# A change to a kernel

A Trainium2 kernel in raw Bass. Each change is traced through the code before it is run; then its result is given, and at the end why.

## The inputs

From the reference program:

~~~python
D_MODEL = 1024
BATCH = 1
SEQ = 2048
DEPTH = 2
GRID_W = 64
CTX_LEN = 256
D_MIX = 1024
FOUR_GROUPS = 4
FOUR_DIM = 64
D_FOUR = FOUR_GROUPS * FOUR_DIM
NA_HEADS = 6
NA_HEAD_DIM = 64
D_NA = NA_HEADS * NA_HEAD_DIM
NA_KH = 8
NA_KW = 16
GLA_HEADS = 4
GLA_DK = 48
GLA_DV = 96
D_GLA_K = GLA_HEADS * GLA_DK
D_GLA_V = GLA_HEADS * GLA_DV
GLA_RANK = 16
GLA_TAU = 16.0
GLA_CHUNK = 64
ROPE_BASE = 10000.0
EPS = 1e-6
IN_SIZES = (D_FOUR, D_FOUR, D_NA, D_NA, D_NA, D_NA, D_GLA_K, D_GLA_K, D_GLA_V, D_GLA_V, GLA_RANK, GLA_RANK)
D_IN = sum(IN_SIZES)
IN_SPLITS = tuple(int(s) for s in np.cumsum(IN_SIZES)[:-1])
_first_inputs = first_inputs
_narrow_inputs = first_inputs
DEPTH_2 = 1
N_HEADS = 8
HEAD_DIM = 64
ATTN_WIDTH = N_HEADS * HEAD_DIM
DILATIONS = ((128, 1), (512, 4), (2048, 16))
BLK = 128
ROPE_THETA = 10000.0
GMLP_GROUPS = 4
GMLP_WIDTH = D_MODEL // 2
GMLP_GROUP_DIM = GMLP_WIDTH // GMLP_GROUPS
CHUNK = 128
IN_COLS = 4 * ATTN_WIDTH + 3 * GMLP_WIDTH
def setup_inputs(seed=0):
    out = dict(first_inputs(seed))
    for name, value in second_inputs(seed + 1).items():
        if name != "x":
            out[name + "_2"] = value
    return out
def setup_inputs(seed=0):
    import zlib
    import numpy as np
    out = dict(_drawn_inputs(seed))
    spreads = {}
    factors = {'ctx': 3.016,
     'q_norm_2': 8.0,
     'k_norm_2': 8.0,
     'ln_v_g_2': 5.587,
     'ln_v_b_2': 6.109,
     'b_spatial_2': 2.918,
     'g_ple_2': 2.861,
     'b_ple_gate_2': 2.991}
    for name, (base, spread) in spreads.items():
        noise = np.random.default_rng([zlib.crc32(name.encode()), seed]).standard_normal(out[name].shape)
        drawn = base * np.exp(spread * noise) if base else spread * noise
        out[name] = __import__('jax').numpy.asarray(drawn.astype(out[name].dtype))
    for name, factor in factors.items():
        out[name] = (out[name] * factor).astype(out[name].dtype)
    return out
~~~

## The kernel

This version passes the check below. Parts that the changes do not touch are left out, as marked.

~~~python
import math
import numpy as np
import concourse.bass as bass
from concourse import mybir
from contextlib import contextmanager
F32 = mybir.dt.float32
F32R = mybir.dt.float32r
I32 = mybir.dt.int32
ALU = mybir.AluOpType
ACT = mybir.ActivationFunctionType
AX = mybir.AxisListType
D = 1024
# ... lines 13 to 68 left out
    def load(self, sp, h):
        g, t = h // 2, 4 * (h // 2 % 4) + 2 * (h % 2)
        if self.stored:
            self.stored.normed(sp, 2 * h)
            self.stored.normed(sp, 2 * h + 1)
        sp.dma_start(self.xb[h % 3], self.src(g).rearrange("(t p) d -> p t d", p=128)[:, t:t + 2, :]).then_inc(self.x_in[h % 3], 16)
    def squares(self, act, h, out):
        act.wait_ge(self.x_in[h % 3], 16 * (h // 3 + 1))
        for t in range(2):
            act.activation(out[:, :], self.xb[h % 3][:, t, :], ACT.Square, accum_out=self.ss[:, h % 2, t:t + 1])
            act.drain()
        act.activation(self.ss[:, h % 2, 2:4], self.ss[:, h % 2, 0:2], ACT.Sqrt, scale=1.0 / D, bias=self.eps[:, 0:1]).then_inc(self.ss_ok, 1)
    def norm(self, dve, h):
        nc, ss = self.nc, self.ss
        dve.wait_ge(self.ss_ok, h + 1)
        nc.vector.reciprocal(ss[:, h % 2, 2:4], ss[:, h % 2, 2:4])
        dve.drain()
        for t in range(2):
            last = nc.vector.tensor_scalar(self.xb[h % 3][:, t, :], self.xb[h % 3][:, t, :], ss[:, h % 2, 2 + t:3 + t], None, ALU.mult)
        last.then_inc(self.xn_ok, 1)
def ada_phase(nc, io, keep, tokens):
    with phase(nc, "ada") as P:
        cs = keep["cs"]
        wk = [P.sb(f"w{k}", [128, 2 * D]) for k in range(KC)]
        cw = P.sb("cw", [128, KC, 32])
        brow = P.sb("brow", [128, 512])
        arow = P.sb("arow", [128, 512])
        nw = P.sb("nw", [128, KC])
        acc = P.ps("acc")
        tp = P.ps("tp")
        sq = P.ps("sq", (128, 1024))
        w_in = [P.sem(f"w_in{k}") for k in range(KC)]
# ... lines 101 to 107 stand in the diff
                for k in range(KC):
                    sp.dma_start(wk[k][:, :], wv[0:1, k, :, 0:2 * D].rearrange("a p n -> p (a n)")).then_inc(w_in[k], 16)
                    if k in (4, 6):
                        tokens.load(sp, k // 2 - 2)
                sp.wait_ge(bz_ok, 1)
                for n in range(4):
                    for r in range(2):
                        sp.dma_start(brow[32 * n + r:32 * n + r + 1, :], io["b_ada"][0:1, n * 512:(n + 1) * 512]).then_inc(b_in, 16)
                sp.dma_start(nw[:, :], io["norm_wT"][0:1, :, :].rearrange("a p k -> p (a k)")).then_inc(b_in, 16)
            @block.gpsimd
            def _(pool):
                nc.gpsimd.memset(cw[:, :, :], 0.0).then_inc(z_ok, 1)
                nc.gpsimd.memset(brow[:, :], 0.0).then_inc(bz_ok, 1)
            @block.scalar
            def _(act):
                act.wait_ge(c_in, 16)
                act.activation(cs[:, :, :], cs[:, :, :], ACT.Silu)
                act.drain()
                act.wait_ge(z_ok, 1)
                act.activation(cw[:, :, 0:2], cs[:, :, :], ACT.Copy).then_inc(c_ok, 1)
                for h in range(2):
                    tokens.squares(act, h, sq)
            @block.tensor
            def _(pe):
                pe.wait_ge(c_ok, 1)
                for k in range(KC):
                    pe.wait_ge(w_in[k], 16)
                    for n in range(4):
                        last = nc.tensor.matmul(acc[32 * n:32 * n + 32, :], cw[:, k, :], wk[k][:, n * 512:(n + 1) * 512],
                                                start=(k == 0), stop=(k == KC - 1))
                last.then_inc(mm_ok, 1)
                pe.wait_ge(rows_ok, 1)
# ... lines 140 to 378 left out
            act.activation(self.hT.hi[:, 2 * kk:2 * kk + 2, self.cols(h)], self.tm[1 + kk // 2], ACT.Copy).then_inc(self.hi_act, 1)
    def pool(self, pool, h):
        for kk in (1, 2, 3):
            if kk == 2:
                pool.wait_ge(self.hi_dve, h + 1)
            else:
                pool.wait_ge(self.hi_act, 2 * h + kk // 2 + 1)
            k2 = slice(2 * kk, 2 * kk + 2)
            self.nc.gpsimd.tensor_tensor(self.hT.lo[:, k2, self.cols(h)], self.tm[0 if kk == 2 else 1 + kk // 2],
                                         self.hT.hi[:, k2, self.cols(h)].bitcast(F32), ALU.subtract).then_inc(self.lo_ok, 1)
    def done(self, eng):
        eng.wait_ge(self.tp_ok, 4 * self.NH)
        eng.wait_ge(self.lo_ok, 3 * self.NH)
def norm_project_cm(P, nc, tokens, hT, ident, scale_of, shift_of, normed, ahead, w, dst, ends, area, rotation, mod=None):
    NC, NH = len(ends), LT // 256
    pair = [(c, a, min(a + 512, ends[c])) for a in range(0, LT, 512) for c in (0, 1) if a < ends[c]]
    blocks = pair + [(c, a, min(a + 512, ends[c])) for c in range(2, NC) for a in range(0, ends[c], 512)]
    used = [[n for n, x in enumerate(blocks) if x[0] == c] for c in range(NC)]
    first, last_use = [u[0] for u in used], [u[-1] for u in used]
    reach = [max(x[2] for x in blocks[:n + 1]) // 256 for n in range(len(blocks))]
    tokens.xb.append(area[1][:, 0:2 * D].rearrange("p (t d) -> p t d", t=2))
    xb, x_in, xn_ok = tokens.xb, tokens.x_in, tokens.xn_ok
    tm = [area[1][:, 2 * D + 512 * j:2 * D + 512 * (j + 1)].rearrange("p (k t) -> p k t", k=2) for j in range(3)]
    raw = [P.sb(f"raw{j}", [128, KC, 128]) for j in range(2)]
    wb = [Split(P.sb, f"wb{j}", [128, KC, 128]) for j in range(2)]
    zo = [P.sb(f"zo{j}", [128, 512]) for j in range(4)]
    tp = [P.ps(f"ntp{b}") for b in range(2)]
    acc = [P.ps(f"acc{b}") for b in range(4)]
    w_in = [P.sem(f"w_in{j}") for j in range(2)]
    z_out = [P.sem(f"z_out{j}") for j in range(4)]
    tp_ok, tp_dve, tp_act = [P.sem(n) for n in ("tp_ok", "tp_dve", "tp_act")]
    first_ok, hi_dve, hi_act, lo_ok = [P.sem(n) for n in ("first_ok", "hi_dve", "hi_act", "lo_ok")]
# ... lines 411 to 417 stand in the diff
                if h >= 3:
                    sp.wait_ge(tp_ok, 4 * (h - 2))
                tokens.load(sp, h)
            def load(c):
                if c >= 2:
                    sp.wait_ge(w_ok, c - 1)
                sp.dma_start(raw[c % 2][:, :, :], w(c)).then_inc(w_in[c % 2], 16)
            if normed:
                rows(0)
                rows(1)
            load(0)
            rows(2)
            load(1)
            rows(3)
            def store(n):
                c, a, b = blocks[n]
                if n in rotation.at:
                    sp.wait_ge(rotation.rot_ok, rotation.at[n] + 1)
                else:
                    sp.wait_ge(ev_act if n % 2 else ev_dve, n // 2 + 1)
                sp.dma_start(dst(c, a, b), zo[n % 4][:, 0:b - a]).then_inc(z_out[n % 4], 16)
            for n, (c, a, b) in enumerate(blocks):
                if n + 4 < NH:
                    rows(n + 4)
                if n == 3:
                    load(2)
                elif n == first[c] and c >= 2 and c + 1 < NC:
                    load(c + 1)
                elif n == first[c] and c + 1 == NC:
                    sp.wait_ge(rotation.rot_ok, len(rotation.at))
                    ahead(sp)
                if n == NH - 1:
# ... lines 450 to 652 left out
        g, s = self.g[:, 0:w], self.s[:, 0:w]
        act.wait_ge(self.g_mm, u // 4 + 1)
        if u:
            act.wait_ge(self.b_out, 16 * u)
        act.activation(g, self.bank[u % 4][:, 0:w], ACT.Identity, bias=self.ba[:, 2 * d + hh:2 * d + hh + 1]).then_inc(self.g_ev, 1)
        act.drain()
        act.activation(s, g, ACT.Abs)
        act.drain()
        act.activation(s, s, ACT.Exp, scale=-1.0)
        act.drain()
        act.activation(s, s, ACT.Ln, bias=1.0).then_inc(self.ln_ok, 1)
    def dve(self, dve, u):
        hh, d, a, w = self.place(u)
        g, s, nc = self.g[:, 0:w], self.s[:, 0:w], self.nc
        dve.wait_ge(self.ln_ok, u + 1)
        nc.vector.scalar_tensor_tensor(s, g, 0.0, s, ALU.min, ALU.subtract)
        dve.drain()
        if d == 0:
            nc.vector.tensor_tensor_scan(g, self.start[:, 0:w], s, 0.0, ALU.mult, ALU.add).then_inc(self.b_ok, 1)
        else:
            nc.vector.tensor_tensor_scan(g[:, ::-1], self.start[:, 0:w], s[:, ::-1], 0.0, ALU.mult, ALU.add).then_inc(self.b_ok, 1)
    def finished(self, sp):
        sp.wait_ge(self.b_out, 16 * 20)
def project_tm(P, nc, hT, first, w, dst, widths, funcs, tiles, heads=None, spatial=None, decays=None, turn=None):
    n_chunks, width = len(funcs), max(widths)
    at = [sum(tiles[:c]) for c in range(n_chunks + 1)]
    raw, w_in = first.raw, first.w_in
    wb = Split(P.sb, "tw", [128, KC, width])
    zo = [P.sb(f"tz{j}", [128, width]) for j in range(3)]
    acc = [P.ps(f"tacc{b}") for b in range(3)]
    k_used = P.sem("k_used")
    hi_ok, lo_dve, lo_pool = P.sem("hi_ok"), P.sem("lo_dve"), P.sem("lo_pool")
# ... lines 685 to 691 stand in the diff
                turn.load(sp, 0)
                first.load(sp)
                turn.load(sp, 1)
                heads.load(sp)
            if decays:
                decays.load(sp)
            def load(c):
                sp.wait_ge(lo_dve, KC // 2 * c)
                sp.wait_ge(lo_pool, KC // 2 * c)
                sp.dma_start(raw[:, :, 0:widths[c]], w(c)).then_inc(w_in, 16)
            for c in range(n_chunks):
                if c + 1 < n_chunks:
                    load(c + 1)
                if turn and c == 1:
                    turn.done(sp)
                    spatial.load(sp)
                for t in range(tiles[c]):
                    n = at[c] + t
                    if turn and c == 0 and t % 2 == 0 and t // 2 + 2 < turn.NH:
                        turn.load(sp, t // 2 + 2)
                    if decays and n - 2 in decays.at:
                        decays.store(sp, decays.at[n - 2])
                    if n in units:
                        heads.finished(sp, units[n])
                    elif spatial and c == n_chunks - 1:
                        spatial.finished(sp, t)
                    else:
                        sp.wait_ge(ev, n + 1)
                    sp.dma_start(dst(c, t), zo[n % 3][:, 0:widths[c]]).then_inc(z_out[n % 3], 16)
            total = at[n_chunks]
            for j in range(3):
                sp.wait_ge(z_out[j], 16 * ((total + 2 - j) // 3))
# ... lines 724 to 859 left out
        self.last = last
# ... lines 861 to 923 left out
            at = 512 + LC if h % 2 else 512 - w.width
            last = eng.tensor_tensor(grid(self.table[y % 2][:, h // 2, at:at + w.width]), self.near[:, h, a:a + w.nr, b:b + w.nc],
                                     grid(self.mask[:, 0:w.width]), ALU.add)
        last.then_inc(self.table_ok, 1)
    def bias(self, nc, dve):
        nc.vector.memset(self.table[0][:, :, 512:512 + LC], 0.0)
        dve.wait_ge(self.lines_in, 16 * 6)
        dve.wait_ge(self.near_in, 16 * NA_H * QR)
        self.build(dve, 0)
def fourier_phase(nc, l, io, keep, na):
    with phase(nc, f"four{l}") as P:
        dch = P.sb("dch", [128, 2, 2, 256])
        wf = P.sb("wf", [128, 2, 256])
        w2 = P.sb("w2", [128, 2, 512])
        fx = P.sb("fx", [128, 2, LT])
        d1 = P.sb("d1", [128, N2, 3, 128])
        d2 = P.sb("d2", [128, 2, 128])
        dc = P.sb("dc", [128, 2, 2, 256])
        NAB = N2 if na.last else N2 + 2
        LF = LX if na.last else LT
        ab = P.sb("ab", [128, N2 + 2, 512])
        yo = [P.sb(f"yo{j}", [128, 512]) for j in range(4)]
        fo = P.sb("fo", [128, NX, 256])
        acc = [P.ps(f"acc{b}") for b in range(6)]
        fx_in, w_in, d1_in, d2_in, w2_mm, w2_ok, ab_mm, ab_dve, ab_act, y_mm, y_ev, o_mm, o_ev = [P.sem(s) for s in (
            "fx_in", "w_in", "d1_in", "d2_in", "w2_mm", "w2_ok", "ab_mm", "ab_dve", "ab_act", "y_mm", "y_ev",
            "o_mm", "o_ev")]
        y_out = [P.sem(f"y_out{j}") for j in range(4)]
        yi_in = [[P.sem(f"yi_in{h}{j}") for j in range(4)] for h in range(2)]
        NY = N2 // 2
        ystore = io["four_y"].rearrange("(h p u) c -> h p u c", h=2, u=NY)
        yload = io["four_y"].rearrange("(h r) (x c) -> h (r x) c", h=2, x=2)
# ... lines 956 to 962 stand in the diff
                sp.dma_start(wf[:, :, :], io["w_four"][l:l + 1, :, :, :].rearrange("a p k n -> p (a k) n")).then_inc(w_in, 16)
                sp.dma_start(fx[:, :, 0:LF], io["zcm"][0:2, :, 0:LF].rearrange("c p t -> p c t")).then_inc(fx_in, 16)
                sp.dma_start(d1[:, :, :, :], io["dft_1"]).then_inc(d1_in, 16)
                sp.dma_start(d2[:, :, :], io["dft_2"]).then_inc(d2_in, 16)
                sp.dma_start(dc[:, :, :, :], io["dft_ctx"]).then_inc(d2_in, 16)
                na.load_lines(sp, io)
                na.load_tokens(sp, io)
                def load_y(h):
                    sp.wait_ge(y_mm, NY * (h + 1))
                    for j in range(4):
                        sp.wait_ge(y_out[j], 32 * (h + 1))
                    for j in range(4):
                        sp.dma_start(ab[:, 4 * j:4 * j + 4, 256 * h:256 * h + 256],
                                     yload[h, j * 512:(j + 1) * 512, :].rearrange("(a p) c -> p a c", p=128)).then_inc(yi_in[h][j], 16)
                for i in range(2 * NY):
                    sp.wait_ge(y_ev, i + 1)
                    sp.dma_start(ystore[i // NY, :, i % NY, :], yo[i % 4][:, :]).then_inc(y_out[i % 4], 16)
                    if i == NY + 1:
                        load_y(0)
                load_y(1)
                for n in range(1, NX, 2):
                    sp.wait_ge(o_ev, first + 5 + n // 4)
                    sp.dma_start(mix[n, :, :, :], fo[:, n, :]).then_inc(na.four_sp, 16)
            @block.gpsimd
            def _(pool):
                na.clear(nc, pool)
                na.load_bias(pool, l, io)
                for r in range(QR):
                    na.load_near(pool, io, r)
                pool.wait_ge(na.q_in, 16)
                for i in range(3):
                    na.queries(nc, i)
# ... lines 995 to 1099 left out
def neighbourhood_phase(nc, l, io, keep, na, pre):
    with phase(nc, f"na{l}") as P:
# ... lines 1102 to 1105 left out
        vc = P.sb("vc", [128, LC // 128, D_NA])
        qt, qt_ok = na.qt, na.qt_ok
        s_sb = [P.sb(f"s{j}", [128, 496 + LC]) for j in range(3)]
        pt = [P.sb(f"pt{j}", [128, 2, 6, 128]) for j in range(2)]
        ot = [P.sb(f"ot{j}", [128, 128]) for j in range(2)]
        st = P.sb("st", [128, 2, NA_H, 4])
        rd = P.sb("rd", [128, 2, NA_H])
        o = [P.sb(f"o{j}", [128, D_NA]) for j in range(2)]
        sp_ps = P.ps("sp", (128, 1536))
        tpa, tpb = [P.ps(f"tpa{j}") for j in range(2)], P.ps("tpb")
        ops, otp = P.ps("ops"), P.ps("otp")
        (vc_in, c_mm, s_mm, m_ok, e_ok, ta_mm, tb_mm, ta_ev, tb_ev, pv_mm, ot_ev, back_mm, o_ev) = [P.sem(s) for s in (
            "vc_in", "c_mm", "s_mm", "m_ok", "e_ok", "ta_mm", "tb_mm", "ta_ev", "tb_ev", "pv_mm", "ot_ev", "back_mm", "o_ev")]
        o_out = [P.sem(f"o_out{j}") for j in range(2)]
        v_in = [P.sem(f"v_in{j}") for j in range(2)]
        windows = na.windows
        NWIN = len(windows)
        tiles = windows + [None] * (0 if na.last else LC // 128)
        units = [(i, h) for i in range(len(tiles)) for h in range(NA_H)]
        NU = len(units)
        NP = NU // 2
        first = 4 * NA_H
        kind_of = [na.kinds.index(w.kind) for w in windows]
        first_tile = [kind_of.index(y) for y in range(len(na.kinds))]
        v_loaded = [sum(len(w.parts) for w in windows[i % 2:i + 1:2]) for i in range(NWIN)]
        def width(i):
            return tiles[i].width if tiles[i] else 0
        def key_tiles(i, h):
            out, c0 = [], LC if h % 2 else 0
            ctx = 0 if h % 2 else width(i)
            if tiles[i]:
                for j, (_, _, nk) in enumerate(tiles[i].chunks()):
# ... lines 1138 to 1144 stand in the diff
                    w = windows[i]
                    if i >= 2:
                        sp.wait_ge(pv_mm, NPT * (i - 1))
                    for j, (r, n, nk) in enumerate(w.chunks()):
                        src = io["ztm"][0:LX, 1024:1024 + D_NA].rearrange("(r c) d -> r c d", c=GRID)[r:r + n, w.m0:w.m0 + w.nc, :]
                        sp.dma_start(v[i % 2][0:nk, j, :], src).then_inc(v_in[i % 2], 16)
                load_v(0)
                sp.dma_start(vc[:, :, :], io["ztm"][LX:LT, 1024:1024 + D_NA].rearrange("(t p) c -> p t c", p=128)).then_inc(vc_in, 16)
                load_v(1)
                for i, w in enumerate(tiles):
                    if i == 2:
                        na.four_stored(sp)
                        pre.load(sp, io)
                    if i + 2 < NWIN:
                        load_v(i + 2)
                    sp.wait_ge(o_ev, i + 1)
                    dst = w.query_rows(io["mix"][:, 256:640]) if w else io["mix"][LX + (i - NWIN) * 128:LX + (i - NWIN + 1) * 128, 256:640]
                    sp.dma_start(dst, o[i % 2][:, :]).then_inc(o_out[i % 2], 16)
                for j in range(2):
                    sp.wait_ge(o_out[j], 16 * (len(tiles) // 2))
            @block.gpsimd
            def _(pool):
                def queries(i):
                    if i >= 3:
                        pool.wait_ge(s_mm, NPT * (i - 2))
                    na.queries(nc, i)
                nc.gpsimd.memset(na.table[1][:, :, 512:512 + LC], 0.0).then_inc(na.zero_ok, 1)
                for i in range(len(tiles)):
                    if i >= 1 and i + 2 < len(tiles):
                        queries(i + 2)
                    for y in range(1, len(na.kinds)):
                        if i == first_tile[y - 1]:
# ... lines 1177 to 1336 left out
def gla_phase(nc, l, io, keep, wo, pre):
# ... lines 1338 to 1341 left out
    order = [fwd, list(range(NCH - 1, LX // CH - 1, -1)) + list(range(LX // CH - 1, -1, -1))]
    KG = (NT + 3) // 4
    with phase(nc, f"gla{l}") as P:
        mask = P.sb("mask", [128, 2, CH], I32)
        twice, after, flat = P.sb("twice", [128, CH]), P.sb("after", [128, CH]), P.sb("flat", [128, 2, CH])
# ... lines 1347 to 1354 left out
        S = P.sb("S", [128, 2, NCH, GDV])
        NQ = LT // GDV
        S_rest = P.sb("S_rest", [128, LT])
        asum = [P.sb(f"asum{j}", [128, 2, CH]) for j in range(2)]
        o = [P.sb(f"o{j}", [128, 2 * GDV]) for j in range(4)]
        score = [P.ps(f"score{j}", (128, 2, 512)) for j in range(2)]
        bank = [score[n // 2][:, n % 2, :] for n in range(4)] + [P.ps(f"bank{n}") for n in range(4, 8)]
        aps = [[bank[2 * j + h] for h in range(2)] for j in range(2)]
        ops_of = lambda g: bank[6:8] if g >= NO + 3 and (g - NO) % 2 else bank[4:6]
        ups = [[[bank[b] for b in pair] for pair in ((6, 7), (0, 1), (2, 3), (4, 5), (6, 7), (6, 7), (6, 7))], [bank[6:8]] * 7]
        back_bank = lambda hh, j: bank[6 + j % 2 if hh else 4 + j % 4]
        UB = 5
        batches = [range(s0, min(s0 + UB, NCH - 1)) for s0 in range(0, NCH - 1, UB)]
        NB = len(batches)
        NS = NCH - 1
        tiles = linear_tiles(l)
        def steps_needed(n):
            return max(order[0].index(2 * n + 1), order[1].index(2 * n))
        QW, QB = LQ // 4, (3, 4)
        build = {5 + 2 * i: i for i in range(NB)}
        pieces = {3: (0, 1), 4: (2, 3), 5: (4, 5), 7: (6,), 9: (7,)}
        def state(hh, d, c):
            if hh == 0:
                return S[:, d, c, :]
            n = 2 * order[d].index(c) + d
            return (k, S_rest, q)[n // NQ][:, n % NQ * GDV:(n % NQ + 1) * GDV]
        names = ("cst_in",
                 "exp_q", "exp_k", "qd_ok", "kd_ok", "kte_ok", "kte_pool", "kt_mm", "kt_ev", "u_mm", "s_ok", "a_mm", "a_ok", "i_mm", "o_mm", "o_ok")
        m = {n: P.sem(n) for n in names}
        b_in = [P.sem(f"b{d}_in") for d in range(2)]
        q_in, k_in = P.sem("q_in"), P.sem("k_in")
        v_in = [P.sem(f"v_in{j}") for j in range(3)]
# ... lines 1387 to 1393 stand in the diff
                    t0, t1 = ((13, NT), (0, 3), (3, 13))[j]
                    sp.dma_start(v[:, t0:t1, :], io["ztm"][128 * t0:128 * t1, 1024 + D_NA:TM].rearrange("(t p) c -> p t c", p=128)).then_inc(v_in[j], 16)
                for cc in range(2):
                    sp.dma_start(mask[64 * cc:64 * cc + 64, :, :],
                                 io["gla_mask"][64 * cc:64 * cc + 64, :, 64 * cc:64 * cc + 64]).then_inc(m["cst_in"], 16)
                load_values(0)
                load_values(1)
                sp.dma_start(qd[1][0][:, :], decay_sums(io, 1, 0)).then_inc(b_in[0], 16)
                sp.dma_start(k[:, :], io["zcm"][11, :, :]).then_inc(k_in, 16)
                load_values(2)
                sp.dma_start(qd[1][1][:, :], decay_sums(io, 1, 1)).then_inc(b_in[1], 16)
                sp.dma_start(q[:, 0:LQ], io["zcm"][9, :, 0:LQ]).then_inc(q_in, 16)
                wo.load_norm(sp, l, io)
                for g in range(2 * NO):
                    hh, n = g // NO, tiles[g % NO]
                    if g == NO:
                        sp.wait_ge(m["o_ok"], NO)
                    if NO <= g < NO + KC:
                        wo.load_row(sp, l, io, g - NO)
                    if g == NO + 4:
                        sp.wait_ge(o_out[NO % 4], 16 * (NO // 4 + 1))
                        wo.load_first(sp, l, io)
                    sp.wait_ge(m["o_ok"], g + 1)
                    sp.dma_start(io["mix"][n * 128:(n + 1) * 128, 640 + hh * 192:640 + (hh + 1) * 192],
                                 o[g % 4][:, :]).then_inc(o_out[g % 4], 16)
                for j in range(4):
                    sp.wait_ge(o_out[j], 16 * (NO // 2))
            @block.tensor
            def _(pe):
                def keys_back(hh, d):
                    if hh:
                        pe.wait_ge(m["kte_pool"], d + 1)
# ... lines 1426 to 1734 left out
        self.last = nc.alloc_semaphore(f"tok{l}_last")
# ... lines 1736 to 1744 left out
def out_phase(nc, l, io, keep, wo, stored):
# ... lines 1746 to 1752 left out
    with phase(nc, f"out{l}") as P:
# ... lines 1754 to 1777 left out
        with nc.Block() as block:
# ... lines 1779 to 2129 left out
def branch_phase(nc, io, keep, fw):
# ... lines 2131 to 2142 left out
    with phase(nc, "br") as P:
# ... lines 2144 to 2152 left out
        ot = [P.sb(f"ot{j}", [128, 4, 128]) for j in range(2)]
        o = [P.sb(f"o{j}", [128, ORW]) for j in range(6)]
        S = [[P.ps(f"S{h}{j}") for j in range(2)] for h in range(2)]
        T = [P.ps(f"T{a}") for a in range(2)]
        O, OT = P.ps("O"), P.ps("OT")
        (band_in, s_mm, m_ok, e_ok, x_mm, x_ev, pv_mm, ot_ev, back_mm, o_ev) = [P.sem(n) for n in (
            "band_in", "s_mm", "m_ok", "e_ok", "x_mm", "x_ev", "pv_mm", "ot_ev", "back_mm", "o_ev")]
        t_mm = [P.sem(f"t_mm{a}") for a in range(2)]
        t_ev = [P.sem(f"t_ev{a}") for a in range(2)]
        ld = [P.sem(f"ld{j}") for j in range(5)]
        lv = [P.sem(f"lv{j}") for j in range(5)]
        out = [P.sem(f"out{j}") for j in range(6)]
        def rows(n):
            br, r, c, b = blocks[n]
            return io["branch"][br].rearrange("(n r) c -> r n c", r=r)[c, b * 128:(b + 1) * 128, :]
        def value_rows(n):
            br, r, c, b = blocks[n]
            w = 8 * r
            return io["z2"].rearrange("(m i r) c -> r i m c", r=r, i=16 // r)[c, :, b * w:(b + 1) * w, D:D + 512]
        def halves(n):
            return (0, 1) if blocks[n][3] else (1,)
        def slots(s):
            n, pairs = steps[s]
            return [(p, w) for p in pairs for w in halves(n)]
        def spans(s):
            n, pairs = steps[s]
            w = 128 * len(halves(n))
            return [(p, w * j // 256, w * j % 256, w) for j, p in enumerate(pairs)]
        def queries(h, p, n):
            _, r, c, b = blocks[n]
            return qT[64 * h:64 * h + 64, p, c + r * 128 * b:c + r * (128 * (b + 1) - 1) + 1:r]
        def keys(h, p, n, b0):
# ... lines 2185 to 2191 stand in the diff
                def load_x(t):
                    if t >= 5:
                        sp.wait_ge(x_mm, 2 * t - 8)
                    sp.dma_start(x[t % 5][:, :], io["z2"][t * 128:(t + 1) * 128, 0:D]).then_inc(ld[t % 5], 16)
                def load_v(n):
                    if n >= 5:
                        sp.wait_ge(pv_mm, ends[n - 4] + 1)
                    sp.dma_start(vp[n % 5][:, :], value_rows(n)).then_inc(lv[n % 5], 16)
                for n in range(2):
                    load_x(n)
                load_v(0)
                for n in range(2, 5):
                    load_x(n)
                for n in range(1, 3):
                    load_v(n)
                for n in range(NB):
                    if n + 5 < NX:
                        load_x(n + 5)
                    if n + 3 < NB:
                        load_v(n + 3)
                    if n % 4 == 2 and n // 4 < KC:
                        fw.load(sp, io, raw, n // 4)
                    if n == NB - 8:
                        fw.load_spatial(sp, io)
                    sp.wait_ge(o_ev, n + 1)
                    sp.dma_start(rows(n), o[n % 6][:, :]).then_inc(out[n % 6], 16)
                for j in range(6):
                    sp.wait_ge(out[j], 16 * (NB // 6))
            @block.tensor
            def _(pe):
                def scores(s):
                    n = steps[s][0]
# ... lines 2224 to 2358 left out
                    act.activation(ot[s % 2][:, 0:k, :], OT[:, 0:128 * k].rearrange("p (a b) -> p a b", b=128), ACT.Copy).then_inc(ot_ev, 1)
                for u in range(AHEAD):
                    taken(u)
                exps(0)
                for s in range(NS + 2):
                    if s + AHEAD < NU:
                        taken(s + AHEAD)
                    if s + 1 < NS:
                        exps(s + 1)
                    if 1 <= s <= NS:
                        values_out(s - 1)
                    if s - 2 in ends:
                        n = steps[s - 2][0]
                        act.wait_ge(back_mm, s - 1)
                        act.activation(o[n % 6][:, 0:512], O[:, :], ACT.Copy).then_inc(o_ev, 1)
def mixed_phase(nc, io, keep, fw):
    with phase(nc, "mo") as P:
        wo = fw.wo
        ws, tril, bs, cst_in, sto = fw.ws, fw.tril, fw.bs, fw.spatial_in, fw.sto
        wsT = P.sb("wsT", [128, 4, 128])
        ob = [P.sb(f"ob{j}", [128, 3, ORW]) for j in range(3)]
        z = [P.sb(f"z{j}", [128, 4, 512]) for j in range(3)]
        h = [P.sb(f"h{j}", [128, D]) for j in range(3)]
        mx = [P.sb(f"mx{j}", [128, D]) for j in range(2)]
        mT = [Split(P.sb, f"mT{j}", [128, KC, 128]) for j in range(2)]
        sm = P.sb("sm", [128, 8, 3, HB])
        junk = P.sb("junk", [128, D])
        accO = [[P.ps(f"accO{j}{i}") for i in range(2)] for j in range(2)]
        TD, TE, SG = P.ps("TD"), P.ps("TE"), P.ps("SG")
        (wsT_mm, wsT_ok, ed_ok, ex_ok, sg_mm, sg_ev, mx_ok, t_mm, hi_act, t_ev, o_mm, h_ok, sq_ok) = [P.sem(n) for n in (
            "wsT_mm", "wsT_ok", "ed_ok", "ex_ok", "sg_mm", "sg_ev", "mx_ok", "t_mm", "hi_act", "t_ev", "o_mm", "h_ok", "sq_ok")]
        ldz = [P.sem(f"ldz{j}") for j in range(3)]
        ldo = [P.sem(f"ldo{j}") for j in range(3)]
# ... lines 2392 to 2398 stand in the diff
                    if t >= 3:
                        sp.wait_ge(mx_ok, t - 2)
                    sp.dma_start(z[t % 3][:, :, :].rearrange("p a b -> p (a b)"), io["z2"][rows(t), 1536:WB]).then_inc(ldz[t % 3], 16)
                    sp.dma_start(ob[t % 3][:, :, :], io["branch"][:, rows(t), :].rearrange("b p c -> p b c")).then_inc(ldo[t % 3], 16)
                load(0)
                load(1)
                for t in range(NX):
                    if t + 2 < NX:
                        load(t + 2)
                    if 3 <= t < KC + 5:
                        fw.load_gate(sp, io, t - 3)
            @block.gpsimd
            def _(pool):
                def load_h(t):
                    if t >= 3:
                        pool.wait_ge(sto[t % 3], 16 * (t // 3))
                    pool.dma_start(h[t % 3][:, :], io["xres"][rows(t), :]).then_inc(ldh[t % 3], 16)
                for t in range(3):
                    load_h(t)
                for t in range(NX):
                    pool.wait_ge(h_ok, t + 1)
                    pool.wait_ge(sq_ok, t + 1)
                    pool.dma_start(io["xres"][rows(t), :], h[t % 3][:, :]).then_inc(sto[t % 3], 16)
                    if 1 <= t and t + 2 < NX:
                        load_h(t + 2)
            @block.tensor
            def _(pe):
                def spatial(t):
                    pe.wait_ge(ldz[t % 3], 16 * (t // 3 + 1))
                    if t >= 1:
                        pe.wait_ge(sg_ev, t)
                    for g in range(4):
                        last = nc.tensor.matmul(SG[:, g * 128:(g + 1) * 128], wsT[:, g, :], z[t % 3][:, 3, g * 128:(g + 1) * 128],
# ... lines 2432 to 2549 left out
                    act.activation(junk[:, :], h[t % 3][:, :], ACT.Square, accum_out=fw.ss[:, 0, t:t + 1]).then_inc(sq_ok, 1)
                weights(0)
                take(0)
                weights(1)
                for t in range(NX):
                    if t + 1 < NX:
                        take(t + 1)
                    if t + 2 < NX:
                        weights(t + 2)
                    if t >= 1:
                        square(t - 1)
                square(NX - 1)
def last_phase(nc, io, keep, fw):
    with phase(nc, "fin") as P:
        gp = P.sb("gp", [128, KC])
        bg = P.sb("bg", [128, D])
        h = [P.sb(f"h{j}", [128, D]) for j in range(4)]
        hn = [P.sb(f"hn{j}", [128, D]) for j in range(2)]
        hT = [Split(P.sb, f"hT{j}", [128, KC, 128]) for j in range(2)]
        pl = [P.sb(f"pl{j}", [128, 256]) for j in range(2)]
        plT = [Split(P.sb, f"plT{j}", [128, 2, 128]) for j in range(2)]
        sg = [P.sb(f"sg{j}", [128, D]) for j in range(2)]
        wl = P.sb("wl", [128, 4, D], F32R)
        accG = [P.ps(f"accG{i}") for i in range(2)]
        accP = [P.ps(f"accP{i}") for i in range(2)]
        TD, TE, TP = P.ps("TD"), P.ps("TE"), P.ps("TP")
        hi = lambda k: fw.wo.hi[:, k, :] if k < KC else fw.wo.lo[:, k - KC, :]
        lo = lambda k: fw.wo.lo[:, k + 2, :] if k < KC - 2 else wl[:, k - KC + 2, :]
        (cst_in, rs_ok, r_ok, w_hi, w_dve, w_pool, hn_ok, t_mm, p_mm, hi_act, t_ev, g_mm, pl_mm, gb_ok, sg_ok, out_ok) = [P.sem(n) for n in (
            "cst_in", "rs_ok", "r_ok", "w_hi", "w_dve", "w_pool", "hn_ok", "t_mm", "p_mm", "hi_act", "t_ev", "g_mm", "pl_mm",
            "gb_ok", "sg_ok", "out_ok")]
        ldh = [P.sem(f"ldh{j}") for j in range(4)]
        ldp = [P.sem(f"ldp{j}") for j in range(2)]
# ... lines 2583 to 2589 stand in the diff
                    if t >= 4:
                        sp.wait_ge(out[t % 4], 16 * (t // 4))
                    fw.stored(sp, t)
                    sp.dma_start(h[t % 4][:, :], io["xres"][rows(t), :]).then_inc(ldh[t % 4], 16)
                    if t >= 2:
                        sp.wait_ge(p_mm, t - 1)
                    sp.dma_start(pl[t % 2][:, :], io["p2"][rows(t), :]).then_inc(ldp[t % 2], 16)
                for t in range(NX):
                    load(t)
                    if t == 0:
                        sp.dma_start(gp[:, :], io["g_ple_T"]).then_inc(cst_in, 16)
                        sp.dma_start(bg[:, :], bcast_rows(io["b_ple_gate"], D)).then_inc(cst_in, 16)
            @block.gpsimd
            def _(pool):
                for k in range(1, KC + 2, 2):
                    pool.wait_ge(w_hi, k + 1)
                    nc.gpsimd.tensor_tensor(lo(k), fw.rows[:, k, :], hi(k).bitcast(F32), ALU.subtract).then_inc(w_pool, 1)
                for t in range(NX):
                    pool.wait_ge(out_ok, t + 1)
                    pool.dma_start(io["out"][0, rows(t), :], h[t % 4][:, :]).then_inc(out[t % 4], 16)
                for j in range(4):
                    pool.wait_ge(out[j], 16 * (NX // 4))
            @block.tensor
            def _(pe):
                def spread(t):
                    pe.wait_ge(ldp[t % 2], 16 * (t // 2 + 1))
                    if t >= 1:
                        pe.wait_ge(t_ev, t)
                    for k in range(2):
                        last = nc.tensor.transpose(TP[:, k * 128:(k + 1) * 128], pl[t % 2][:, k * 128:(k + 1) * 128], keep["ident"][:, :])
                    last.then_inc(p_mm, 1)
                    pe.wait_ge(hn_ok, t + 1)
                    for k in range(KC):
# ... lines 2623 to 2735 left out
        order = [2, 3, 0, 1, 4, 5, 6]
# ... lines 2737 to 2752 left out
    last = l == DEPTH - 1
# ... lines 2754 to 2763 left out
                order = [0, 1, 8, 9, 10, 11, 2, 3, 4, 5, 6, 7]
                ends = [LX if last and c in (0, 1, 2, 3, 4, 9) else LT for c in order]
                late = P.sb("area", [128, 3584])
                norm_project_cm(P, nc, tokens, hT, keep["ident"],
                                lambda k, g: keep["scale"][:, k, g // 4:g // 4 + 1],
                                lambda k, g: keep["shift"][:, k, g // 4:g // 4 + 1], l > 0, first.load,
                                lambda c: io["w_cm"][l * CM + order[c], :, :, :], lambda c, a, b: io["zcm"][order[c], :, a:b], ends, [area, late],
                                Rotation(P, nc, io, area, (2, 3, 4, 5)), None if last else Modulation(P, nc, io, keep, late))
            with phase(nc, f"tm{l}") as P:
                tiles = [NX if last else NT] * 2 + [NT] * 2
                project_tm(P, nc, hT, first, lambda c: io["w_gate" if c < 2 else "w_val"][l * 2 + c % 2, :, :, :],
                           lambda c, t: io["ztm"][t * 128:(t + 1) * 128, (c * 512 if c < 2 else 256 + c * 384):(c * 512 + 512 if c < 2 else 640 + c * 384)],
                           [512, 512, 384, 384], [ACT.Silu] * 2 + [ACT.Copy] * 2, tiles, decays=DecaySums(P, nc, l, io, tiles))
    with phase(nc, f"pre{l}") as Q:
        pre = LinearInputs(Q, nc)
        with phase(nc, f"nain{l}") as P:
            na = Neighbourhood(P, last)
            fourier_phase(nc, l, io, keep, na)
            pre.place(P, LX if last else LT)
            neighbourhood_phase(nc, l, io, keep, na, pre)
        with phase(nc, f"wo{l}") as P:
            wo = OutputWeights(P, nc, l, pre)
            gla_phase(nc, l, io, keep, wo, pre)
            out_phase(nc, l, io, keep, wo, stored)
def program(nc, io):
    keep = {
        "ident": nc.alloc_sbuf_tensor("ident", [128, 128], F32),
        "eps": nc.alloc_sbuf_tensor("eps", [128, 1], F32),
        "cs": nc.alloc_sbuf_tensor("cs", [128, KC, 2], F32),
        "shift": nc.alloc_sbuf_tensor("shift", [128, KC, 2], F32),
        "scale": nc.alloc_sbuf_tensor("scale", [128, KC, 2], F32),
        "g_in": nc.alloc_sbuf_tensor("g_in", [128, KC], F32),
# ... lines 2796 to 2802 stand in the diff
                sp.dma_start(keep["g_in"][:, :], io["g_in_T"]).then_inc(g_in, 16)
                sp.wait_ge(ident_in, 16)
                sp.wait_ge(g_in, 16)
            @block.vector
            def _(dve):
                nc.vector.memset(keep["eps"][:, :], EPS).then_inc(eps_ok, 1)
                dve.wait_ge(eps_ok, 1)
    stored = None
    for l in range(DEPTH):
        before, stored = stored, TokenStores(nc, l, 7 if l == DEPTH - 1 else 5)
        first_layer(nc, l, io, keep, before, stored)
    second_block(nc, io, keep, stored)
def laid_out(a):
    f = lambda n: np.ascontiguousarray(a[n])
    sizes = (256, 256, 384, 384, 384, 384, 192, 192, 384, 384, 16, 16)
    at = np.cumsum((0,) + sizes)
    w = f("w_in")
    fx, fg, nq, nk, nv, ng, gq, gk, gv, gg, zf, zb = (w[:, :, at[i]:at[i + 1]] for i in range(12))
    def heads_padded(t, n=GH):
        out = np.zeros(t.shape[:-1] + (n, 64), t.dtype)
        out[..., :GDK] = t.reshape(t.shape[:-1] + (n, GDK))
        return out.reshape(t.shape[:-1] + (n * 64,))
    gqz = heads_padded(gq)
    gqz[..., GDK:64], gqz[..., 64 + GDK:128] = zf, zb
    cm = np.concatenate([fx, nq, nk, gqz, heads_padded(gk)], -1)
    def chunks(t, m):
        L = t.shape[0]
        return np.ascontiguousarray(t.reshape(L, KC, 128, -1, m).transpose(0, 3, 2, 1, 4).reshape(-1, 128, KC, m))
    wa = np.zeros((DEPTH, 64, 256), np.float32)
    wa[:, 0:RANK] = heads_padded(f("w_alpha_fwd"))
    wa[:, 32:32 + RANK] = heads_padded(f("w_alpha_bwd"))
    ba = np.stack([heads_padded(f("b_alpha_fwd")), heads_padded(f("b_alpha_bwd"))], 1)
# ... lines 2835 to 2921 left out
~~~

## The check

Each version is built for the chip and then run in the instruction-level simulator with its race detector on. The run must end, and the outputs must be finite and agree with the reference within bounds. A version can fail by a data race, a semaphore race, a deadlock, NaN or inf, wrong values, a read of memory that it has not written, or a refusal by the build. The simulator fills memory that was never written with NaN and refuses most reads of bytes that still belong to an earlier tile.

## Change 1, to the kernel above

~~~diff
--- before.py
+++ after.py
@@ -101,7 +101,7 @@
         c_in, b_in, z_ok, bz_ok, c_ok, rows_ok, cols_ok, mm_ok = [P.sem(s) for s in (
             "c_in", "b_in", "z_ok", "bz_ok", "c_ok", "rows_ok", "cols_ok", "mm_ok")]
         wv = io["w_ada"].rearrange("l (k p) n -> l k p n", p=128)
-        with nc.Block() as block:
+        with nc.Block(no_gpsimd_drain=True) as block:
             @block.sync
             def _(sp):
                 sp.dma_start(cs[:, :, :], io["cT"]).then_inc(c_in, 16)
@@ -411,7 +411,7 @@
     mm_ok, ev_dve, ev_act, w_ok = [P.sem(s) for s in ("mm_ok", "ev_dve", "ev_act", "w_ok")]
     rotation.plan(blocks, tp)
     cols = lambda h: slice(256 * h, 256 * (h + 1))
-    with nc.Block() as block:
+    with nc.Block(no_gpsimd_drain=True) as block:
         @block.sync
         def _(sp):
             def rows(h):
@@ -685,7 +685,7 @@
     z_out = [P.sem(f"tz_out{j}") for j in range(3)]
     units = {n: u for u, n in enumerate(at[c] + t for c in range(n_chunks) if funcs[c] is None for t in range(tiles[c]))}
     mm_ok, ev = [P.sem(s) for s in ("tmm_ok", "tev")]
-    with nc.Block() as block:
+    with nc.Block(no_gpsimd_drain=True) as block:
         @block.sync
         def _(sp):
             if turn:
@@ -956,7 +956,7 @@
         first = 0 if na.last else 1
         NO = first + 8
         mix = io["mix"][0:LX, 0:256].rearrange("(a b c) d -> b a c d", a=16, b=16)
-        with nc.Block() as block:
+        with nc.Block(no_gpsimd_drain=True) as block:
             @block.sync
             def _(sp):
                 sp.dma_start(dch[:, :, :, :], io["dft_ch"]).then_inc(w_in, 16)
@@ -1138,7 +1138,7 @@
                     out.append((0, j, nk, c0))
                     c0 += nk
             return out + [(1, j, 128, ctx + j * 128) for j in range(LC // 128)]
-        with nc.Block() as block:
+        with nc.Block(no_gpsimd_drain=True) as block:
             @block.sync
             def _(sp):
                 def load_v(i):
@@ -1387,7 +1387,7 @@
         o_out = [P.sem(f"o_out{j}") for j in range(4)]
         def group(g):
             return range(4 * g, min(4 * g + 4, NT))
-        with nc.Block() as block:
+        with nc.Block(no_gpsimd_drain=True) as block:
             @block.sync
             def _(sp):
                 def load_values(j):
@@ -2185,7 +2185,7 @@
             _, r, c, b = blocks[n]
             w = 8 * r
             return kT[64 * h:64 * h + 64, p, c::r, w * (b + b0):w * (b + 1)].rearrange("p i (b m) -> p b i m", m=w)
-        with nc.Block() as block:
+        with nc.Block(no_gpsimd_drain=True) as block:
             @block.sync
             def _(sp):
                 sp.dma_start(nat[:, :], io["band"]).then_inc(band_in, 16)
@@ -2392,7 +2392,7 @@
         ldh = [P.sem(f"ldh{j}") for j in range(3)]
         NCST = 3
         rows = lambda t: slice(t * 128, (t + 1) * 128)
-        with nc.Block() as block:
+        with nc.Block(no_gpsimd_drain=True) as block:
             @block.sync
             def _(sp):
                 def load(t):
@@ -2583,7 +2583,7 @@
         out = [P.sem(f"out{j}") for j in range(4)]
         rows = lambda t: slice(t * 128, (t + 1) * 128)
         part = lambda k, i: (hi(k)[:, i * 512:(i + 1) * 512], lo(k)[:, i * 512:(i + 1) * 512])
-        with nc.Block() as block:
+        with nc.Block(no_gpsimd_drain=True) as block:
             @block.sync
             def _(sp):
                 def load(t):
@@ -2796,7 +2796,7 @@
     }
     with phase(nc, "start") as P:
         ident_in, eps_ok, g_in = P.sem("ident_in"), P.sem("eps_ok"), P.sem("g_in")
-        with nc.Block() as block:
+        with nc.Block(no_gpsimd_drain=True) as block:
             @block.sync
             def _(sp):
                 sp.dma_start(keep["ident"][:, :], io["ident"]).then_inc(ident_in, 16)
~~~

### Trace

**Step 1. The hunks in order.** Each replaces `nc.Block()` by `nc.Block(no_gpsimd_drain=True)`. No buffer, bank, shape or semaphore line changes.
- 101: `ada_phase`; Pool memsets `cw`, `brow`; `z_ok`, `bz_ok`.
- 411: `norm_project_cm`; Pool writes `hT.lo`; `lo_ok`.
- 685: `project_tm`; Pool's share of the weight split; `lo_pool`.
- 956: `fourier_phase`; Pool clears, loads bias and near rows, copies queries.
- 1138: `neighbourhood_phase`; Pool writes `na.table[1]` and queries; `zero_ok`.
- 1387: `gla_phase`; Pool body left out; `kte_pool` is one of its semaphores.
- 2185: `branch_phase`; Pool body left out.
- 2392: `mixed_phase`; Pool loads and stores `h`; `ldh`, `sto`.
- 2583: `last_phase`; Pool writes `lo(k)` and stores the output; `w_pool`, `out`.
- 2796: `start`; no Pool body printed.

The block of `out_phase` keeps `nc.Block()`.

**Step 2. What leaves the program.** By its name the flag removes the Pool drain at the end of a block. A drain waits for the engine to go idle, so it covers compute instructions still running on the Q7 cores. Whether the closing barrier itself changes is not shown. The question is then whether the last Pool work of each block is awaited by another engine or by Pool before the block ends. If it is not, the next phase can reuse bytes that Pool still reads or writes.

**Step 3. `start` and `ada_phase`.** `start` has sync waits on `ident_in` 16 and `g_in` 16, and a vector wait on `eps_ok` 1; Pool has nothing outstanding. In `ada_phase` the two memsets end in `.then_inc(z_ok, 1)` and `.then_inc(bz_ok, 1)`. ScalarE runs `act.wait_ge(z_ok, 1)` before it writes `cw`, and sync runs `sp.wait_ge(bz_ok, 1)` before the `brow` loads. Both increments sit on the engine instructions, so they mean completion. Both Pool writes are complete before those engines can finish the block.

**Step 4. `norm_project_cm`.** For each h the loop has kk = 1, 2, 3, so Pool raises `lo_ok` three times. LT is 2048 + 256 = 2304, so in `norm_project_cm` NH = 9 and the total is 27. At h = 0 the count reaches 3, at h = 4 it reaches 15, at h = 8 it reaches 27. Consecutive Pool instructions do not order the Q7 cores against each other, but each increment waits for all eight cores of its own instruction, and the full count covers all 27. The low parts feed matmuls, which gives the count a consumer in this block. Other Pool work from `Rotation` or `Modulation` is not printed.

**Step 5. `project_tm`.** Sync waits `lo_pool >= KC // 2 * c` before reloading `raw`: with KC = 8 and four chunks the last load, c = 3, waits for 12. The total of four chunks is 16. The last four Pool pieces are therefore not covered by a sync wait. Are they loose? They make the low weights for chunk 3, whose matmuls must read them before `ev` can reach its last value and the stores can go. The sync tail then waits for all `z_out`. The PE wait itself is in left-out lines, but this dependency exists independently of a drain.

**Step 6. `fourier_phase` into `neighbourhood_phase`.** Pool calls `na.load_near` for QR rows, waits `na.q_in` 16, then runs `na.queries` for i = 0, 1, 2. These may still be running at the block's end. The buffers belong to `na`, made in the surrounding `nain` phase, so closing `four` does not release them. The next block takes `qt, qt_ok = na.qt, na.qt_ok`, a semaphore carried across blocks. The near rows have `dve.wait_ge(self.near_in, 16 * NA_H * QR)` before `build`. The bytes survive and the consumers have completion semaphores.

In the next block Pool starts with the memset to `na.table[1]` carrying `zero_ok`. For i = 1 it issues queries 3, for a middle i = 8 queries 10, and its last call makes the last tile's queries. Those are needed by the score matmuls of that tile, hence before its `o_ev` and sync's final `o_out` waits. Table builds end in `table_ok`. Their exact waits are left out.

**Step 7. `gla_phase` and `branch_phase`.** The printed PE line `pe.wait_ge(m["kte_pool"], d + 1)` awaits one Pool product in GLA. The sync tails await every output store: `16 * (NO // 2)` on four semaphores, and `16 * (NB // 6)` on six. The remaining Pool instructions are left out, so a trailing unused one cannot be excluded or asserted.

**Step 8. `mixed_phase`, the exposed tail.** Output rows are 2048, so NX = 16. At t = 0 Pool waits `h_ok` 1 and `sq_ok` 1, then stores h[0]. At t = 7 it stores h[1] and `load_h(9)` waits `sto[0] >= 48`. At t = 13 `load_h(15)` waits `sto[0] >= 80`, covering store 12. Stores 13, 14 and 15 have no later wait in this block.

Can `last_phase` overwrite their sources? Its `pl[0]` load follows `fw.stored(sp, 0)`, and the body of `stored` and the address overlap are not printed. Did the drain close this? The Trainium skill's DMA page says a transfer's landing is known by its full completion increment; engine idleness concerns Pool and descriptor generation, not SDMA data. If the removed drain also tracked queued DMAs, this would be the place of a race. No printed line shows that it did. The semaphores `sto` live on `fw`, so the cross-phase stores are tracked explicitly. Pool compute has no part in this block.

**Step 9. `last_phase`.** Pool makes k = 1, 3, 5, 7, 9 and raises `w_pool` to 5; those low weights are matmul inputs. At t = 15 it issues the output store from h[3]. It then waits all four `out[j]` at `16 * (NX // 4)` = 64. That wait sits on Pool itself and covers every output transfer.

**Step 10. Hang or semaphore faults.** No body gains a wait or loses a named increment. A barrier that still counts Pool would still see it arrive, merely earlier. Reuse of a phase's semaphores could race only with an unfinished Pool increment; the printed compute increments have consumers. `out_phase`, whose stores cross layers through `TokenStores`, retains the drain.

**Step 11. Weighing.** No certain failure follows. The riskiest access is the reuse of `h` bytes from the end of `mixed_phase` while stores 13 to 15 read them; the line relied on is `fw.stored(sp, t)` together with `sto`, and its body is unseen. A data race there, or from unseen Pool work in GLA or branch, is the main alternative. The forecast is a pass, with moderate confidence.

Verdict before the run: it passes the check (chance of passing: 71 in 100).

### Result

The version failed with a data race.

~~~text
RaceCondition: Single-core race (core 0)
WRITE(fin_pl0) without proper synchronization with prior op READ(mo_h0) that updates fw_sto0 to 96, but this WRITE only waited on fw_sto0 >= 80 since its last clear or decrement (179 increments before that are not counted). Both are SDMA packets (numbered per (queue, engine) ring, over the whole run, in the order their producers registered them): prior is packets on SWDGE queue 0 (qPoolDynamic) engines 0,1,2,3,4,5,6,7,8,9,10,11,12,13,14,15 (#293 on engine 0); current is packets on HWDGE queue of SP (qSPDynamicHW) engines 0,1,2,3,4,5,6,7,8,9,10,11,12,13,14,15 (#1197 on engine 0): different DMA  [cut]
Prior Instruction I-38793 :  PL DMACopy wait:S[mo_sq_ok]>=16 out=[dt.float32@scr_xres_set+1966080:[[1024, 128], [1, 1024]]] in=[dt.float32@mo_h0_set:[[1024, 128], [1, 1024]]] queue=qPoolDynamic mode=Copy oob_is_err=True cce_op=AluOpType.bypass single_packet=False ant_dge_precooked=False  update:S[fw_sto0]+=16
Current Instruction I-40722 :  SP DMACopy out=[dt.float32@fin_pl0_set:[[256, 128], [1, 256]]] in=[dt.float32@in_p2_set:[[256, 128], [1, 256]]] queue=qSPDynamicHW mode=Copy oob_is_err=True cce_op=AluOpType.bypass single_packet=False ant_dge_precooked=True  update:S[fin_ldp0]+=16
~~~

## Trying a fix

The prior operation is Pool's store from `mo_h0` at offset 1966080 = 15 * 128 * 1024, so row block 15; it raises `fw_sto0` to 96. The current one is sync's first `pl[0]` load, covered only by `fw_sto0` >= 80. That 80 is likely inherited from Pool's `load_h(15)`. The middle of the message is cut. Stores to `sto[0]` are t = 0, 3, 6, 9, 12, 15; nothing in `mixed_phase` waits for the sixth. Hunk 2392 removed the drain that had covered it, so step 8's trust in `fw.stored` fails for address reuse. A repair can await stores 13, 14 and 15 before the block closes: 80, 80 and 96 on `sto[1]`, `sto[2]`, `sto[0]`. Waiting on Pool covers every later reuse. `last_phase` already awaits its Pool stores; no other printed Pool store lacks a tail wait.

~~~diff
--- before.py
+++ after.py
@@ -2422,4 +2422,6 @@
                     if 1 <= t and t + 2 < NX:
                         load_h(t + 2)
+                for j in range(3):
+                    pool.wait_ge(sto[j], 16 * ((NX + 2 - j) // 3))
             @block.tensor
             def _(pe):
~~~

With NX = 16 the waits are 96, 80 and 80, exactly the totals that six, five and five stores raise, so no hang follows if `sto` starts at zero, as `load_h` already assumes. The closing barrier should carry them to sync and the other engines. No space is added. The remaining risk is a second exposed Pool transfer or an unprinted barrier detail, but the reported race already lies in the last phase. Chance of passing: 91 in 100.

The patched version passed the check.

The pass confirms that waiting on `sto` for 96, 80 and 80 orders the stores before the next phase; the patched version was not run on a chip. The patch cures the fault and keeps all ten flags. It gives up the overlap of stores 13 to 15 with the closing of `mixed_phase`. The message concerns `h[0]` only, so the waits for `h[1]` and `h[2]` rest on reasoning and were not tested alone.

## Why change 1 failed

A write to a buffer must be ordered after the last DMA that reads it. Within one ring, that is one queue of one DMA engine, a later packet's write already comes after an earlier packet's read. Here the read is on Pool's queue and the write on sync's, so the order has to come from elsewhere; the Trainium skill's DMA page names the full completion increment as the sign that a transfer has finished. Before the change the Pool drain at the end of `mixed_phase` stood in for that wait, since the unchanged kernel passes the same check.

A chip can be harmed by the failing version: late reads could put `p2` bytes into `xres`. Whether the drain alone gave this order on silicon is unsettled: what `nc.Block` emits is not printed, and the runs show only how the checker treats it. The added waits do not depend on it.

The trace in hindsight. Step 8 found the stores of t = 13, 14 and 15 without a later wait. It then let `fw.stored(sp, t)` close the risk, and step 11 relied on it.

The call is made with t = 0 before the first `pl` load. By its argument it guards row tile 0 for the `xres` read that follows. Nothing printed ties it to store 15 or to the freed `h[0]`. `h` is also allocated inside `phase(nc, "mo")`, so the next phase may take its bytes at once.

Step 2 narrowed the drain to compute on the Q7 cores. Step 8 noted that a drain tracking queued DMAs would make this a race, yet it was weighed as unlikely. The unchanged kernel passes and the version without the drain races, which shows that the checker does count it.

Step 8's sentence that the stores are "tracked explicitly" is also wrong: the semaphores count them, but no wait for the last count precedes the write. The patched version adds that wait.

The counts in steps 4, 5 and 9 hold.

To carry over. When `no_gpsimd_drain=True` is added to a block, list the Pool-issued DMAs that no wait covers by the block's end, and compare each semaphore's final value with the highest wait before the next phase can write their buffers. A wait that guards one row tile does not guard a buffer read by a later store.
